# A change to a kernel

A Trainium2 kernel in raw Bass. Each change is traced through the code before it is run; then its result is given, and at the end why.

## The inputs

From the reference program:

~~~python
D_MODEL = 1024
BATCH = 1
SEQ = 128
DEPTH = 2
DEC_BATCH = 1
DEC_SEQ = 256
PAST_LEN = 128
GRID_W = 64
N_EVEN = (DEPTH + 1) // 2
N_ODD = DEPTH // 2
EPS = 1e-6
GN_EPS = 64e-5
ROPE_BASE = 10000.0
Q_BLOCK = 128
H_A = 4
DK_A = 64
DV_A = 128
ALPHA_RANK = 16
GATE_NORM = 16.0
CHUNK = 64
H_B = 8
N_B = 64
W_LORA = 64
A_LORA = 64
G_LORA = 128
H_C = 8
Q_RANK = 256
KV_RANK = 128
NOPE_C = 64
ROPE_C = 32
DV_C = 64
H_D = 4
DH_D = 64
DV_D = 128
N_EXPERTS = 16
N_GROUPS = 4
EXPERTS_PER_GROUP = N_EXPERTS // N_GROUPS
TOP_K = 2
D_FF_EXPERT = 512
MIX_WIDTH = H_A * DV_A + H_B * N_B
EVEN_SPLITS = (H_A * DK_A, H_A * DK_A, H_A * DV_A, H_A * DV_A, 2 * ALPHA_RANK,
               H_B * N_B, H_B * N_B, H_B * N_B, 2 * W_LORA, 2 * A_LORA, G_LORA)
ODD_SPLITS = (Q_RANK, KV_RANK, ROPE_C, H_D * 2 * DH_D, H_D * 2 * DH_D, H_D * DV_D)
EVEN_COLS = sum(EVEN_SPLITS)
ODD_COLS = sum(ODD_SPLITS)
kernel_name = 'hybrid_diffusion_prefix_trunk_step'
~~~

The reference program's inputs, by name, type and shape:

~~~text
x_prompt: float32 [1, 128, 1024]
x_sample: float32 [1, 256, 1024]
state_gla: float32 [1, 1, 2, 4, 64, 128]
state_rwkv: float32 [1, 1, 2, 8, 64, 64]
cache_mla_ckv: float32 [1, 1, 128, 128]
cache_mla_krope: float32 [1, 1, 128, 32]
cache_diff_k: float32 [1, 1, 4, 2, 128, 64]
cache_diff_v: float32 [1, 1, 4, 128, 128]
c: float32 [1, 1024]
c_ctx: float32 [1024]
norm_g: float32 [2, 2, 1024]
w_mod: float32 [2, 1024, 6144]
b_mod: float32 [2, 6144]
ev_w_in: float32 [1, 1024, 3488]
gla_a_up: float32 [1, 2, 16, 256]
gla_a_b: float32 [1, 2, 256]
gla_o_g: float32 [1, 128]
rw_w0: float32 [1, 2, 512]
rw_w2: float32 [1, 2, 64, 512]
rw_a0: float32 [1, 2, 512]
rw_a2: float32 [1, 2, 64, 512]
rw_g2: float32 [1, 128, 512]
rw_kk: float32 [1, 512]
rw_ka: float32 [1, 512]
rw_rk: float32 [1, 8, 64]
rw_gn_g: float32 [1, 512]
rw_gn_b: float32 [1, 512]
ev_w_out: float32 [1, 1024, 1024]
od_w_in: float32 [1, 1024, 1952]
mla_qa_g: float32 [1, 256]
mla_q_up: float32 [1, 256, 768]
mla_kva_g: float32 [1, 128]
mla_kv_up: float32 [1, 128, 1024]
mla_qn_g: float32 [1, 96]
mla_kn_g: float32 [1, 96]
diff_qn_g: float32 [1, 64]
diff_kn_g: float32 [1, 64]
diff_lam: float32 [1, 4, 64]
diff_subln_g: float32 [1, 128]
od_w_out: float32 [1, 1024, 1024]
moe_w_router: float32 [1024, 16]
moe_b_router: float32 [16]
moe_w_gate: float32 [2, 16, 1024, 512]
moe_w_up: float32 [2, 16, 1024, 512]
moe_w_down: float32 [2, 16, 512, 1024]
~~~

## The kernel

This version passes the check below. Parts that the changes do not touch are left out, as marked.

~~~python
import math
from contextlib import ExitStack
import concourse.bass as bass
from concourse import mybir
F32 = mybir.dt.float32
I32 = mybir.dt.int32
ALU = mybir.AluOpType
ACT = mybir.ActivationFunctionType
AX = mybir.AxisListType
P = 128
D = 1024
KD = D // P
TILES = 3
NTOK = TILES * P
CH = 64
# ... lines 16 to 29 left out
for _n, _w in [("ident", 128), ("fold", 2), ("one", 1), ("half", 2), ("eye", 64), ("bias", 8), ("tie", 16),
               ("lt", 128), ("le", 128), ("gt", 128), ("ge", 128),
               ("lvl0", 384), ("lvl1", 384), ("tri0", 128), ("tri1", 128), ("ones", 128),
# ... lines 33 to 41 left out
for _n, _w in [("earlier", 128), ("ones", 128), ("tri16", 256), ("pos", 16), ("rank", 16), ("key", 16), ("extra", 144), ("slots", CAP),
# ... lines 43 to 73 left out
def bc(ap, axis, n):
    a = ap.unsqueeze(axis)
    shape = list(a.shape)
    shape[axis] = n
    return a.broadcast_to(shape)
def build(nc, io, known):
    seen = {}
    count = {"pe": 0, "act": 0, "dve": 0, "pool": 0}
    with ExitStack() as ctx:
# ... lines 83 to 85 left out
        def sem(name):
            if name not in sems:
                sems[name] = ctx.enter_context(nc.semaphore(name))
            return sems[name]
        for e in count:
            sem(e)
        def tick(engine, *name):
            count[engine] += 1
            if name:
                seen[name] = (engine, count[engine])
            return sem(engine), 1
        def when(*name):
            engine, value = known.get(name, ("pe", 1)) if known is not None else ("pe", 1)
            if known and name not in known:
                raise KeyError(name)
            return sem(engine), value
# ... lines 102 to 109 left out
        PB = ctx.enter_context(nc.psum_tensor("PB", [P, 8, 512], F32))
        cst = sb("cst", NCONST)
        cols = sb("cols", NCOL)
        x = sb("x", TILES * D)
        hT = sb("hT", KD * NTOK)
        ring = sb("ring", SLOTS * CHUNK)
        gate = sb("gate", 2 * 2 * D)
        modT = sb("modT", 2 * 96)
# ... lines 118 to 122 left out
        gatek = sb("gatek", 2 * TILES)
        rows_i = ctx.enter_context(nc.sbuf_tensor("rows_i", [P, 2 * TILES], I32))
# ... lines 125 to 133 stand in the diff
        xv = x[:, :].rearrange("p (t d) -> p t d", t=TILES)
        hTv = hT[:, :].rearrange("p (k n) -> p k n", k=KD)
        slot = [ring[:, s * CHUNK:(s + 1) * CHUNK].rearrange("p (k n) -> p k n", k=KD) for s in range(SLOTS)]
        slot_dn = [ring[:, s * CHUNK:(s + 1) * CHUNK].rearrange("p (k n) -> p k n", k=KF) for s in range(SLOTS)]
        gatev = gate[:, :].rearrange("p (c s d) -> p c s d", c=2, s=2)
        mrow = gate[:, 0:D].rearrange("p (b n) -> p b n", b=2)
        scTv = scT[:, :].rearrange("p (k c) -> p k c", c=32)
        zeros = gate[:, D:2 * D]
        modTv = modT[:, :].rearrange("p (l j c) -> p l j c", l=2, c=2)
        mulAv = mulA[:, :].rearrange("p (l s k c) -> p l s k c", l=2, s=2, c=2)
        ident = C("ident")
        def carve(at):
            pos = [at]
# ... lines 147 to 153 stand in the diff
        E = take(2 * EVEN).rearrange("p (t n) -> p t n", t=2)
        rowsE = take(NROW_E)
# ... lines 156 to 162 left out
        tok = [take(4 * 512).rearrange("p (a n) -> p a n", a=4) for k in range(2)]
        tokm = tok[0]
# ... lines 165 to 168 left out
        X8 = take(512).rearrange("p (h n) -> p h n", h=8)
        XT8 = take(512).rearrange("p (h n) -> p h n", h=8)
# ... lines 171 to 177 stand in the diff
        tmpE = take(512), take(512)
        gla_gain = take(128)
        rw_gains = gate[:, 3 * D:4 * D]
        g2w = gate[:, 2 * D:2 * D + 512]
# ... lines 182 to 195 left out
        sqb = arena[:, 22352:22352 + D]
# ... lines 197 to 219 left out
        sq2 = take(2 * D).rearrange("p (b n) -> p b n", b=2)
# ... lines 221 to 239 left out
        MOD_PAIRS = {p: mods_units[u] for p, u in zip((10, 12, 14, 16, 18), (17, 21, 25, 33, 37))}
        take = carve(0)
        slots_x = take(3 * CHUNK)
        xb = take(2 * D).rearrange("p (b d) -> p b d", b=2)
# ... lines 244 to 252 left out
        yg = slots_x[:, 0:6 * D].rearrange("p (c d) -> p c d", c=6)
        htok = take(TILES * D).rearrange("p (t d) -> p t d", t=TILES)
# ... lines 255 to 270 left out
        mods_unit = {(0, 0): (0, 4), (0, 1): (0, 5), (1, 0): (0, 6), (1, 1): (0, 7), (1, 2): (0, 8), (1, 3): (0, 9)}
# ... lines 272 to 291 left out
        for i, (kind, src, name) in enumerate(stream):
# ... lines 293 to 441 left out
        def _(pool):
            def dma(dst, src, name):
                pool.dma_start(dst, src).then_inc(sem(name), 16)
            dma(cols[:, :], io["cols"], "ld_cols")
# ... lines 446 to 449 left out
            dma(rowsE, io["rows_even"].partition_broadcast(P), "ld_even")
            pool.wait_ge(*when("aup0"))
            dma(aup[32:35, :], io["rows_bias"][0:3], "ld_even")
            dma(aup[64:66, :], io["rows_bias"][3:5], "ld_even")
            for d in range(2):
                dma(aup[16 * d:16 * d + 16, 256 * d:256 * d + 256], io["gla_a_up"][d], "ld_even")
            dma(w2, io["rw_w2"], "ld_even")
            dma(a2, io["rw_a2"], "ld_even")
            dma(g2w, io["rw_g2"], "ld_gain")
            dma(rw_gains, io["rows_gain"][0:1024].partition_broadcast(P), "ld_gain")
            dma(gla_gain, io["rows_gain"][1024:1152].partition_broadcast(P), "ld_gain")
            dma(brout[:, :], io["b_router"].partition_broadcast(P), "ld_router")
            dma(wrout[:, :], io["w_router"], "ld_router")
            def mul(out, a, b, *name):
                nc.gpsimd.tensor_tensor(out, a, b, ALU.mult).then_inc(*tick("pool", *name))
            def level_blocks(g, n, q, v, lvl):
# ... lines 466 to 475 left out
                if v == 1:
# ... lines 477 to 479 left out
                    nc.gpsimd.tensor_tensor(XT, bc(C("eye"), 1, 4), XT, ALU.subtract).then_inc(*tick("pool", "XT", *w, 0))
# ... lines 481 to 495 left out
            def prep(g, n, a, name, i):
                pool.wait_ge(*when(name, g, n))
                k = tok[n % 2]
                rows = kkn[:, i, :] if a == 0 else E[:, i, ER:ER + 512]
                mul(k[:, a, :], k[:, a, :], rows, "tok" + name, g, n)
            def all_units(g):
                for n, (i, d) in enumerate(units[g]):
                    lvl = C("lvl0") if d == 0 else C("lvl1")
# ... lines 504 to 519 left out
            for d in range(2):
                dma(io["new_state_gla"][d].rearrange("h k v -> k h v"), SG[0:64, d, :, :], "st_gla")
            pool.wait_ge(*when("state_out_T"))
            for d in range(2):
                dma(io["new_state_rwkv"][d].rearrange("h v k -> v h k"), stg[64 * d:64 * d + 64, :, :], "st_rwkv")
            pool.wait_ge(sem("st_gla"), 2 * 16)
            pool.wait_ge(sem("st_rwkv"), 2 * 16)
            for d in range(2):
# ... lines 528 to 537 stand in the diff
                    pool.indirect_dma_start(xb[0:cap, b, :], None, Hd,
                                            bass.IndirectOffsetOnAxis(ap=tab[0:cap, col:col + 1], axis=0),
# ... lines 540 to 563 left out
            dma(rowsO, io["rows_odd"].partition_broadcast(P), "ld_odd")
            dma(qup, io["mla_q_up"].rearrange("(k p) n -> p k n", p=P), "ld_odd")
            dma(kvup, io["mla_kv_up"], "ld_odd")
            dma(cckv, io["cache_mla_ckv"], "ld_odd")
            dma(ckr, io["cache_mla_krope"], "ld_odd")
            for m in range(8):
# ... lines 570 to 575 stand in the diff
            for m in range(8):
                dma(io["new_dk"][m // 2, m % 2], O[:, 0, OKD + 64 * m:OKD + 64 * m + 64], "st_cache")
            for h in range(4):
# ... lines 579 to 584 stand in the diff
            reader = [None] * 8
            def claim(b, *name):
                if reader[b] is not None:
                    pe.wait_ge(*when(*reader[b]))
                reader[b] = name
            def mm(out, lhsT, rhs, start=True, stop=True, **k):
                return nc.tensor.matmul(out, lhsT, rhs, start=start, stop=stop, **k)
            def tp(out, in_, n=P):
                return nc.tensor.transpose(out, in_, ident[0:n, 0:n])
# ... lines 594 to 605 left out
            def mod_columns(l, n, bank, b, at=0):
                pe.wait_ge(*when("mrow", l, n))
                if at == 0:
                    claim(bank, "modT", l, n)
                reader[bank] = ("modT", l, n)
# ... lines 611 to 622 stand in the diff
                    ins = mm(PB[:, bank, 0:ncol], hTv[:, k, t * P:(t + 1) * P], w[:, k, 0:ncol], k == 0, k == KD - 1)
                    if k == KD // 2 and middle:
# ... lines 625 to 656 left out
            def out_projection(l):
                pe.wait_ge(sem("ld_router"), 32)
                w = [chunk_landed("outp", l, n) for n in range(2)]
                for j, t in enumerate(order[l]):
                    for b in range(2):
                        pe.wait_ge(*when("mT", l, t, b))
                    for n in range(2):
                        def middle():
                            if (l, j, n) == (0, 1, 1):
                                even_mixed_T(1, 0, 1)
# ... lines 667 to 676 stand in the diff
                            norm(l, 1, (order[l][j - 1],))
                        if j and n == 1:
# ... lines 679 to 688 left out
            def norm(l, s, tiles=range(TILES)):
                for t in tiles:
                    j = order[l].index(t) if s else t
                    pe.wait_ge(*when("xn", l, s, t))
                    for b in range(2):
                        claim(6 + b, "hT", l, s, t, b)
                        for k in range(4):
                            ins = tp(PB[:, 6 + b, 128 * k:128 * k + 128],
# ... lines 697 to 713 left out
            def lora_T(g, i):
                pe.wait_ge(*when("lora", g, i))
                claim(6 + i, "loT", g, i)
                for j, (c0, n) in enumerate([(EWL, 128), (EAA, 128), (EGL, 128), (EAL, 32)]):
                    ins = tp(PB[0:n, 6 + i, 128 * j:128 * j + 128], E[:, i, c0:c0 + n])
# ... lines 719 to 725 left out
            def gla_sums(g, n):
                i, d = units[g][n]
                inc, rest = (C("le"), C("gt")) if d == 0 else (C("ge"), C("lt"))
# ... lines 729 to 733 left out
            def totals(g, n):
# ... lines 735 to 738 left out
                for h in range(8):
                    both(lambda c, r: mm(PB[64 - 64 * c:128 - 64 * c, 1, 16 + h:17 + h], lw[r, 64 * h:64 * h + 64], C("ones")[r, 0:1]))
                for h in range(4):
                    for e in range(2):
                        ins = mm(PB[64 * e:64 * e + 64, 1, 2 * h:2 * h + 2], la[:, 64 * h:64 * h + 64], C("half"))
                ins.then_inc(*tick("pe", "totals", g, n))
            def gla_turn(g, n):
                pe.wait_ge(*when("gqk", g, n))
                claim(7, "GT", g, n)
                for a in range(2):
                    for h in range(4):
                        ins = both(lambda c, r: mm(PB[r, 7, 256 * a + 64 * h:256 * a + 64 * h + 64], tg[r, a, 64 * h:64 * h + 64],
                                                   ident[r, r]))
# ... lines 752 to 855 left out
            def levels(g, n, last):
# ... lines 857 to 881 left out
                for v in range(1, 6):
                    for q in range(2):
# ... lines 884 to 887 left out
                        if (v, q) == (1, 0):
                            mod_rows(*mods_unit[g, n], 1, 6)
# ... lines 890 to 900 left out
            def solve(g, n):
                i, d = units[g][n]
                k = tok[n % 2]
# ... lines 904 to 923 left out
                for h in range(8):
                    both(lambda c, r: mm(PB[r, 0, 64 * h:64 * h + 64], k[r, 1, 64 * h:64 * h + 64], ident[r, r], h == 0, False,
# ... lines 926 to 958 left out
            def states_T(name, src):
                claim(0, name)
                for h in range(8):
                    ins = both(lambda d, r: mm(PB[r, 0, 64 * h:64 * h + 64], src[r, h, :], ident[r, r]))
                ins.then_inc(*tick("pe", name + "_p"))
            def even_gate(g, i, bank, *reads):
                pe.wait_ge(sem("ld_gain"), 48)
                claim(bank, *reads)
                mm(PB[:, bank, :], loT[:, i, 2, :], g2w).then_inc(*tick("pe", "gm", g, i))
            def even_mixed_T(g, i, t):
                mixed_T(("omix", g, i), lambda k: (oG if k < 4 else yR)[:, i, 128 * (k % 4):128 * (k % 4) + 128], t, 0)
            def mixed_T(name, src, t, l):
                pe.wait_ge(*when(*name))
                for b in range(2):
                    claim(6 + b, "mT", l, t, b)
                    for k in range(4):
                        ins = tp(PB[:, 6 + b, 128 * k:128 * k + 128], src(4 * b + k))
                    ins.then_inc(*tick("pe", "mixT", l, t, b))
            def router(l):
                for t in range(TILES):
                    for b in range(2):
                        claim(2 * t + b, "htok_c", l, t, b)
# ... lines 981 to 987 stand in the diff
                for t in range(TILES + 1):
                    for q in range(t):
                        ins = mm(PB[:, 3, 16 * t:16 * t + 16], M("ones"), mask[:, 16 * q:16 * q + 16], q == 0,
                                 t == TILES and q == t - 1)
# ... lines 992 to 998 stand in the diff
                for j in range(6):
# ... lines 1000 to 1013 left out
            def rows_T(L, i, c, b):
# ... lines 1015 to 1018 left out
                for k in range(KD):
                    ins = tp(PB[:, k // 4, CAP * (k % 4):CAP * (k % 4) + CAP], xb[0:CAP, b, 128 * k:128 * k + 128], CAP)
# ... lines 1021 to 1049 left out
            def hidden_T(L, i, c, b, cap, ahead):
                pe.wait_ge(*steps_of(L, "hid", i, c))
                pe.wait_ge(*steps_of(L, "xT_a", i, c + ahead))
                if cap == CAP:
                    for k in range(SETS):
                        tp(PB[:, 0, CAP * k:CAP * k + CAP], hid[0:CAP, b, 128 * k:128 * k + 128], CAP)
                    for s in range(SETS):
                        ins = nc.tensor.transpose(PB[:, 0, FS - CAP + GRP * s:FS - CAP + GRP * s + GRP],
                                                  hid[CAP:P, b, 128 * s:128 * s + 128], ident[CAP:P, CAP:P])
                else:
                    for k in range(2):
                        ins = tp(PB[:, 0, 128 * k:128 * k + 128], hid[:, b, 128 * k:128 * k + 128])
# ... lines 1062 to 1122 left out
            def latents_T():
# ... lines 1124 to 1132 left out
                tp(PB[:, 5, 0:128], cckv).then_inc(*tick("pe", "cT", 3))
            def heads_up(n):
                kind, j = head_items[n]
                pe.wait_ge(*when("cqT", j if kind == "q" else [0, 3, 1, 2][j]))
                for b in range(2):
                    claim(6 + b, "raw", n)
                    if kind == "q":
# ... lines 1140 to 1145 left out
            def heads_T(n):
                pe.wait_ge(*when("heads", n))
                for b in range(2):
                    claim(4 + b, "headsT", n, b)
                    for h in range(4):
                        ins = tp(PB[0:96, 4 + b, 128 * h:128 * h + 128],
                                 hds[n % 2][:, 96 * (4 * b + h):96 * (4 * b + h) + 96])
                    ins.then_inc(*tick("pe", "heads_p", n, b))
            def pairs_T(out, t, src, b):
                claim(b, out, t)
                for h in range(4):
                    ins = tp(PB[:, b, 128 * h:128 * h + 128], src(h))
# ... lines 1158 to 1160 left out
            def attend():
# ... lines 1162 to 1179 left out
                def turn(u):
# ... lines 1181 to 1184 left out
                    for k in range(n):
                        ins = tp(PB[:, 2 + b, 128 * k:128 * k + 128], probs[:, from_ % 4, 128 * k:128 * k + 128])
# ... lines 1187 to 1204 left out
                def turn4(b):
                    pe.wait_ge(*when("prob4", b))
                    claim(2 + b % 2, "probT4", b)
                    for j in range(4):
                        ins = tp(PB[:, 2 + b % 2, 128 * j:128 * j + 128], prob4[b % 2][:, j, :])
# ... lines 1210 to 1223 left out
                for b in range(4):
# ... lines 1225 to 1227 left out
                    else:
                        scores(14 + b)
# ... lines 1230 to 1235 stand in the diff
                    for u in (2 * p + 2, 2 * p + 3):
                        if u < 48:
# ... lines 1238 to 1244 left out
                    if p in MOD_PAIRS:
                        for h in range(2):
# ... lines 1247 to 1252 stand in the diff
            for n in range(EARLY_MODS):
                for h in range(2):
# ... lines 1255 to 1262 left out
            for g, tiles in enumerate(((0,), (1, 2))):
# ... lines 1264 to 1266 left out
                def ahead(n):
# ... lines 1268 to 1272 left out
                    if g and n == 1:
                        even_mixed_T(0, 0, 0)
# ... lines 1275 to 1282 left out
                    if n == 5:
                        for i in range(len(tiles)):
# ... lines 1285 to 1290 stand in the diff
                        for ln in mods_chunk[n - 1]:
                            mod_columns(*ln, columns[n], mods_ein.index(ln) % 2)
# ... lines 1293 to 1338 left out
        def _(act):
# ... lines 1340 to 1342 left out
            def fn(out, in_, f, *name, **k):
                step(nc.scalar.activation(out, in_, f, **k), *name)
# ... lines 1345 to 1348 left out
            def copies(name, tiles, chunks, width, dst, after=None):
                bank = 0
                for n in range(chunks):
                    ncol = min(512, width - 512 * n)
                    for i in range(len(tiles)):
                        if bank % 2 == 0:
                            act.wait_ge(*when(*name, "p", n, i))
                            fn(dst[:, i, 512 * n:512 * n + ncol], PB[:, bank % 4, 0:ncol], ACT.Copy, *name, "evac", n, i)
# ... lines 1357 to 1359 left out
            def square(l, s, t, *ready):
                if ready:
                    act.wait_ge(*when(*ready))
# ... lines 1363 to 1374 stand in the diff
                    cond = 0 if t == 0 else 1
                    for k in range(4, 8):
                        fn(hTv[:, k, t * P:(t + 1) * P], PB[:, 7, 128 * (k - 4):128 * (k - 4) + 128], ACT.Identity,
                           *(("hT", l, s, t, 1) if k == 7 else ()), scale=mulAv[:, l, s, k, cond:cond + 1],
                           bias=modTv[:, l, 24 * s + k, cond:cond + 1])
# ... lines 1380 to 1382 left out
            def turned4(b):
# ... lines 1384 to 1386 left out
                fn(probT4[b % 2].rearrange("p h n -> p (h n)"), PB[:, 2 + b % 2, :], ACT.Copy, "probT4", b)
            def weights_T(u):
# ... lines 1389 to 1392 left out
                fn(probT[:, b, :, :].rearrange("p k n -> p (k n)")[:, 0:n], PB[:, 2 + b, 0:n], ACT.Copy, "probT", u)
            def heads_raw(n):
                kind, j = head_items[n]
# ... lines 1396 to 1399 left out
                if kind == "q":
                    for b in range(2):
                        fn(buf[:, 384 * b:384 * b + 384], PB[:, 6 + b, 0:384], ACT.Copy, *(("raw", n) if b else ()))
                else:
                    v = buf.rearrange("p (h n) -> p h n", h=8)
                    for b in range(2):
                        src = PB[:, 6 + b, :].rearrange("p (h n) -> p h n", h=4)
                        fn(v[:, 4 * b:4 * b + 4, 0:64], src[:, :, 0:64], ACT.Copy)
                        fn(vC[:, j, 4 * b:4 * b + 4, :], src[:, :, 64:128], ACT.Copy, *(("raw", n) if b else ()))
                    kr = ckr if j == 1 else O[:, [0, None, 1, 2][j], OKR:OKR + 32]
                    fn(v[:, :, 64:96], bc(kr, 1, 8), ACT.Copy)
                fn(hqs[n % 2], buf, ACT.Square, "hsq", n)
            def oin_copy(p):
# ... lines 1413 to 1415 left out
                fn(O[:, t, 512 * n:512 * n + ncol], PB[:, p % 4, 0:ncol], ACT.Copy, "oin", "evac", n, t)
# ... lines 1417 to 1420 left out
            def heads_out(n):
                kind, j = head_items[n]
                dst = hTv if kind == "q" else kT
                for b in range(2):
                    act.wait_ge(*when("heads_p", n, b))
                    fn(dst[0:96, 4 * b:4 * b + 4, 128 * j:128 * j + 128],
                       PB[0:96, 4 + b, :].rearrange("p (k n) -> p k n", k=4), ACT.Copy, "headsT", n, b)
            def pair_out(out, t, b):
                act.wait_ge(*when(out + "_p", t))
                dst = dqT if out == "dqT" else dkT
                fn(dst[:, :, 128 * t:128 * t + 128], PB[:, b, :].rearrange("p (k n) -> p k n", k=4), ACT.Copy, out, t)
# ... lines 1432 to 1463 left out
            def mod_row(l, n, bank, b):
                act.wait_ge(*when("modr", l, n))
                fn(mrow[:, b, :], PB[:, bank, :], ACT.Copy, "mrow", l, n)
# ... lines 1467 to 1563 left out
            def rows_copy(L, i, c, b):
                act.wait_ge(*steps_of(L, "xT_p", i, c))
                act.wait_ge(*steps_of(L, "gu", i, c - L["k"]))
                nc.scalar.activation(xT[:, b, 0:4 * CAP], PB[:, 0, 0:4 * CAP], ACT.Copy).then_inc(L["S"]["xT_a"], 1)
# ... lines 1568 to 1572 left out
            def store(L, i, c, b, row, cap):
# ... lines 1574 to 1576 left out
                nc.scalar.activation(yb[:, b, 0:n], PB[:, 6, 0:n], ACT.Copy).then_inc(L["S"]["y_a"], 1)
# ... lines 1578 to 1588 left out
            def experts(l):
                L = base_loop[l]
                rows_copy(L, None, 0, 0)
                nc.scalar.activation(xT[:, 0, 4 * CAP:8 * CAP], PB[:, 1, 0:4 * CAP], ACT.Copy).then_inc(L["S"]["xT_v"], 1)
# ... lines 1593 to 1645 left out
            for g, tiles in enumerate(((0,), (1, 2))):
# ... lines 1647 to 1651 left out
                def ahead(n):
# ... lines 1653 to 1656 left out
                    if g and n == 2:
                        act.wait_ge(*when("omix", 0, 0))
                        act.wait_ge(*when("zeros"))
                        act.dma_start(Yd[0:XROW, :].rearrange("(b p) d -> p b d", p=CAP)[SMALL:CAP, :, :], bc(zeros[SMALL:CAP, :], 1, NE))\
                            .then_inc(sem("y_zero"), 16)
                    if g and n == 5:
                        act.dma_start(Yd[XROW:ROWS, :].rearrange("(b p) d -> p b d", p=CAP), bc(zeros[0:CAP, :], 1, NX))\
                            .then_inc(sem("y_zero"), 16)
# ... lines 1665 to 1693 left out
            act.wait_ge(*when("gm", 1, 0))
            act.wait_ge(*when("even", 1, 1))
            fn(tmpE[1], PB[:, 4, :], ACT.Copy, "gmc", 1, 0)
# ... lines 1697 to 1699 left out
            for l in range(2):
                if l == 1:
# ... lines 1702 to 1726 left out
                    for p in PAIRS_AT:
                        if p - 1 in MOD_PAIRS:
                            mod_row(*MOD_PAIRS[p - 1], 5, 0)
# ... lines 1730 to 1736 left out
                            weights_T(u)
                        if p in (8, 17):
# ... lines 1739 to 1745 stand in the diff
                    modulated(l, 1, (t,))
                act.wait_ge(*when("rt", l, order[l][2]))
                fn(small[:, 128:176], PB[:, 5, 0:48], ACT.Sigmoid, "scores", l)
                for t in range(TILES):
                    for b in range(2):
                        act.wait_ge(*when("htok_p", l, t, b))
                        fn(htok[:, t, 512 * b:512 * b + 512], PB[:, 2 * t + b, :], ACT.Copy, "htok_c", l, t, b)
# ... lines 1753 to 1759 stand in the diff
                if l == 0:
                    square(1, 0, 0, "x_moe", 0, 0)
# ... lines 1762 to 1769 left out
        def _(dve):
# ... lines 1771 to 1774 left out
            def tt(out, a, b, op, *name):
                step(V.tensor_tensor(out, a, b, op), *name)
# ... lines 1777 to 1781 left out
            def cp(out, a, *name):
                step(V.tensor_copy(out, a), *name)
# ... lines 1784 to 1790 left out
            def mod_chunk(l, n, bank, at=0):
                dve.wait_ge(*when("modp", l, n))
                tt(modTv[:, l, 4 * n:4 * n + 4, :], PB[:, bank, at:at + 8].rearrange("p (j c) -> p j c", c=2),
                   bc(cols[:, COL_BM + 48 * l + 4 * n:COL_BM + 48 * l + 4 * n + 4], 2, 2), ALU.add, "modT", l, n)
                for s in range(2):
                    if n == 6 * s + 3:
# ... lines 1797 to 1815 stand in the diff
            def modulated(l, s, tiles=range(TILES)):
                for t in tiles:
                    cond = 0 if t == 0 else 1
                    dve.wait_ge(*when("xnT", l, s, t, 0))
                    for k in range(4):
                        ts(hTv[:, k, t * P:(t + 1) * P], PB[:, 6, 128 * k:128 * k + 128],
                           mulAv[:, l, s, k, cond:cond + 1], modTv[:, l, 24 * s + k, cond:cond + 1],
                           ALU.mult, ALU.add, *(("hT", l, s, t, 0) if k == 3 else ()))
            def copies(name, tiles, chunks, width, dst, after=None):
                bank = 0
                for n in range(chunks):
                    ncol = min(512, width - 512 * n)
                    for i in range(len(tiles)):
                        if bank % 2:
                            dve.wait_ge(*when(*name, "p", n, i))
                            cp(dst[:, i, 512 * n:512 * n + ncol], PB[:, bank % 4, 0:ncol], *name, "evac", n, i)
# ... lines 1832 to 1836 left out
            def lora_T(g, i):
                dve.wait_ge(*when("lora_T", g, i))
                for j, n in ((0, 128), (1, 128), (3, 32)):
                    cp(loT[0:n, i, j, :], PB[0:n, 6 + i, 128 * j:128 * j + 128])
# ... lines 1841 to 1856 left out
            def gla_att(g, n):
                tri = C("tri0" if units[g][n][1] == 0 else "tri1", 64, 64)
# ... lines 1859 to 1873 left out
            def prep(g, n, part):
                i, d = units[g][n]
                u, k = (g, n), tok[n % 2]
# ... lines 1877 to 1894 left out
            def turns(g, n):
                for j in (1, 3):
                    dve.wait_ge(*when("tT", g, n, j))
                    cp(TT[:, j, :, :].rearrange("p a n -> p (a n)"), PB[:, TURN[j], :], "TT", g, n, j)
            def gram(g, n):
                d = units[g][n][1]
                tri, lvl_t = (C("tri0"), C("lvl1")) if d == 0 else (C("tri1"), C("lvl0"))
                for q in range(2):
# ... lines 1903 to 1913 left out
                    tt(X, bc(C("eye"), 1, 4), X, ALU.subtract, "X", g, n, q, 0)
            def levels(g, n, last):
                for v in range(1, 6):
# ... lines 1917 to 1927 left out
                    if v == 1:
                        mod_chunk(*mods_unit[g, n], 6)
# ... lines 1930 to 1943 left out
            def solve(g, n, first):
                for q in range(2):
                    dve.wait_ge(*when("uu", g, n, q))
                    cp(UU[:, 4 * q:4 * q + 4, :].rearrange("p h n -> p (h n)"), PB[:, 4 + q, 0:256], "U", g, n, q)
# ... lines 1948 to 1951 left out
                tt(MT, bc(C("eye"), 1, 8), PB[:, 1, :].rearrange("p (h n) -> p h n", h=8), ALU.add, "MT", g, n)
# ... lines 1953 to 1994 left out
            def rwkv_gated(g, i, gm):
                tt(yR[:, i, :], yR[:, i, :], gm, ALU.mult, "omix", g, i)
            def mixed(l, t):
                for b in range(2):
                    dve.wait_ge(*when("mixT", l, t, b))
# ... lines 2000 to 2006 stand in the diff
                    gla_squares(1, 0, tmpE[0])
                    rwkv_centered(1, 0, tmpE[0])
                    gla_gated(1, 0)
                    mixed(0, 2)
                for j, t in enumerate(order[l]):
                    cond = 0 if t == 0 else 1
                    for n in range(2):
# ... lines 2014 to 2020 stand in the diff
                        tt(xs, xs, gated, ALU.add, *(("x_mid", l, t) if n else ()))
# ... lines 2022 to 2027 left out
                            modulated(l, 1, (order[l][j - 1],))
# ... lines 2029 to 2036 stand in the diff
                def w(n):
# ... lines 2038 to 2049 left out
                tie = bc(C("tie").rearrange("p (e j) -> p e j", e=4), 1, 12)
# ... lines 2051 to 2086 left out
                cp(cum, PB[:, 3, 48:64])
# ... lines 2088 to 2122 left out
                cp(rows_i[:, :], picked, "dst", l)
# ... lines 2124 to 2127 left out
                cp(xtab[:, NE:NE + NX], off[:, 0:NX])
                cp(xtab[:, 31:32], cum[:, 15:16])
                tt(big16, bc(rk, 1, 16), bc(M("rank"), 2, 16), ALU.is_equal)
                tt(big16, big16, bc(M("pos"), 1, 16), ALU.mult)
                red(off, big16)
                cp(xtab[:, 0:NE], off, "rows", l)
# ... lines 2134 to 2185 left out
                    for m, ln in enumerate(mods_gap):
                        mod_chunk(*ln, 4 + m % 2)
# ... lines 2188 to 2194 stand in the diff
                tt(xv[:, t, :], xv[:, t, :], y0, ALU.add, "x_moe", l, t)
            def rope(v, t, kind, nh, tmp):
                w = 32 if kind == "c" else 64
                q = w // 4
                cos = bc(C("cos" + kind, w * (t - 1), w), 1, nh)
                sin = C("sin" + kind, w * (t - 1), w).rearrange("p (a b q) -> p a b q", a=2, b=2)
# ... lines 2201 to 2216 left out
            def heads_norm(n):
                kind, j = head_items[n]
                t = j if kind == "q" else [0, 0, 1, 2][j]
# ... lines 2220 to 2223 left out
                tt(hv, hv, bc(R(rowsO, "mla_qn_g" if kind == "q" else "mla_kn_g"), 1, 8), ALU.mult)
# ... lines 2225 to 2227 left out
            def pair_norm(t, part=0):
# ... lines 2229 to 2239 left out
                if part in (2, 3):
                    b = part - 2
                    sin = C("sind", 64 * (t - 1), 64).rearrange("p (a b q) -> p a b q", a=2, b=2)
                    tt(tmp[:, :, :, b, :], w[:, :, :, 1 - b, :], bc(sin[:, :, b, :], 1, 16), ALU.mult)
                if part == 4:
                    tt(v, v, bc(C("cosd", 64 * (t - 1), 64), 1, 16), ALU.mult)
                if part == 5:
                    tt(v, v, turned, ALU.add, "dqk", t)
            def oin_copy(p):
# ... lines 2249 to 2251 left out
                cp(O[:, t, 512 * n:512 * n + ncol], PB[:, p % 4, 0:ncol], "oin", "evac", n, t)
            def odd_prepare():
# ... lines 2254 to 2265 left out
                for t in range(4):
                    dve.wait_ge(*when("cT", t))
                    if t < 3:
                        cp(cqT[:, :, t * P:(t + 1) * P], PB[:, 4 + t % 2, 0:256].rearrange("p (k n) -> p k n", k=2))
                        cp(ckT[:, [0, 2, 3][t], :], PB[:, 4 + t % 2, 256:384], "cqT", t)
                    else:
                        cp(ckT[:, 1, :], PB[:, 5, 0:128], "cqT", 3)
# ... lines 2273 to 2296 left out
            def attend():
# ... lines 2298 to 2363 left out
                for b in range(4):
# ... lines 2365 to 2367 left out
                    elif b == 3:
                        top(16)
# ... lines 2370 to 2375 stand in the diff
                for p in PAIRS_AT:
                    if p - 2 in MOD_PAIRS:
                        mod_chunk(*MOD_PAIRS[p - 2], 5)
# ... lines 2379 to 2384 left out
                    if p == 8:
                        for part in (2, 3, 4):
# ... lines 2387 to 2392 stand in the diff
                        subnorm(p // 16)
                    if p in (9, 19):
# ... lines 2395 to 2412 left out
            for g, tiles in enumerate(((0,), (1, 2))):
                if g == 0:
                    step(V.memset(loT[32:64, :, 3, :], 1.0))
                def ahead(n):
# ... lines 2417 to 2420 left out
                    if g and n in (1, 2, 3):
                        for ln in mods_chunk[n - 1]:
# ... lines 2423 to 2428 stand in the diff
                    if n == 1:
                        for i in range(len(tiles)):
# ... lines 2431 to 2449 left out
                else:
                    dve.wait_ge(sem("ld_sg"), 4 * 16)
                    dve.wait_ge(*when("state_in_p"))
                    cp(SR, PB[:, 0, :].rearrange("p (h n) -> p h n", h=8), "state_in")
# ... lines 2454 to 2464 left out
                if g == 0:
                    dve.wait_ge(*when("state_out_p"))
                    cp(stg, PB[:, 0, :].rearrange("p (h n) -> p h n", h=8), "state_out")
                    cp(small[:, 72:73], small[:, 70:71], "state_out_T")
# ... lines 2469 to 2473 left out
                    dve.wait_ge(*when("gm", 0, 0))
                    rwkv_gated(0, 0, PB[:, 7, :])
                else:
                    dve.wait_ge(*when("gm", 1, 1))
# ... lines 2478 to 2499 left out
def constants():
# ... lines 2501 to 2507 left out
    put("ident", a == b)
# ... lines 2509 to 2513 left out
    row, col = np.arange(P)[:, None] % CH, np.arange(CH)[None, :]
    pair = [(row >> (v + 1) == col >> (v + 1), (row >> v) % 2, (col >> v) % 2) for v in range(6)]
    put("lvl0", np.concatenate([near & (r == 0) & (k == 1) for near, r, k in pair], 1))
    put("lvl1", np.concatenate([near & (r == 1) & (k == 0) for near, r, k in pair], 1))
    put("tri0", np.concatenate([row < col, row <= col], 1))
    put("tri1", np.concatenate([row > col, row >= col], 1))
    put("eye", row == col)
# ... lines 2521 to 2537 left out
    for kind, dim in (("c", 32), ("d", 64)):
        half = dim // 2
        inv = (1.0 / (np.float32(10000.0) ** (np.arange(0, half, 2, dtype=np.float32) / np.float32(half)))).astype(np.float32)
        tok = np.arange(256)
# ... lines 2542 to 2614 left out
~~~

## The check

Each version is built for the chip and then run in the instruction-level simulator with its race detector on. The run must end, and the outputs must be finite and agree with the reference within bounds. A version can fail by a data race, a semaphore race, a deadlock, NaN or inf, wrong values, a read of memory that it has not written, or a refusal by the build. The simulator fills memory that was never written with NaN and refuses most reads of bytes that still belong to an earlier tile. The race detector takes semaphore waits and drains, with what follows from them, as order. Queue order serves between TensorE's matmuls and transposes, except in the row-tile case below; on another engine it does not order a compute instruction's write after an earlier compute instruction's read, whatever the distance. It also counts as data races, when nothing orders them, two engines on one PSUM bank and 32-partition quadrant, reads included; two matmuls from different row tiles of one tiling mode into one bank and quadrant; and two Pool instructions in which different Q7 cores both read or both write the same 16 partitions, the cores being counted from each operand's start partition. A wait on an engine's compute instruction covers its earlier compute instructions. Most reads of SBUF or PSUM bytes last written under another tensor's name are refused, padding included.

## Change 1, to the kernel above

~~~diff
--- before.py
+++ after.py
@@ -125,9 +125,11 @@
         xtab = ctx.enter_context(nc.sbuf_tensor("xtab", [P, 32], I32))
         tab = ctx.enter_context(nc.sbuf_tensor("tab", [P, 32], I32))
         Hd = nc.dram_tensor("tokens", (NTOK, D), F32, kind="Internal").ap()
+        Gd = nc.dram_tensor("gate_rows", (4, 2, D), F32, kind="Internal").ap()
         Yd = nc.dram_tensor("expert_out", (ROWS, D), F32, kind="Internal").ap()
         arena_words = 27240
         arena = sb("arena", arena_words)
+        grow = arena[0:16, arena_words - P:arena_words]
         def C(name, lo=0, n=None):
             s, w = _C[name]
             return cst[:, s + lo:s + (w if n is None else lo + n)]
@@ -147,7 +149,7 @@
             def take(words):
                 a = pos[0]
                 pos[0] += words
-                assert pos[0] <= arena_words, pos[0]
+                assert pos[0] <= arena_words - P, pos[0]
                 return arena[:, a:a + words]
             return take
         take = carve(0)
@@ -171,7 +173,6 @@
         T18 = take(512).rearrange("p (h n) -> p h n", h=8)
         LJ8 = take(512).rearrange("p (h n) -> p h n", h=8)
         QT, MT, SM = X8, LJ8, T18
-        diag = [t.rearrange("p a n -> p (a n)").rearrange("p (a n) -> p a n", n=512) for t in tok]
         aup = take(512)
         w2 = take(512)
         a2 = take(512)
@@ -528,10 +529,26 @@
                 for e in range(2):
                     dma(SG[64 * e:64 * e + 64, d, :, :], io["state_gla"][d].rearrange("h k v -> k h v"), "ld_sg")
                 dma(stg[64 * d:64 * d + 64, :, :], io["state_rwkv"][d].rearrange("h v k -> v h k"), "ld_sr")
+            def gates_out(l, s):
+                pool.wait_ge(*when("grow", l, s))
+                dma(Gd[2 * l + s].rearrange("c (j p) -> (c j) p", p=P), grow, "gate_stored")
+                pool.wait_ge(sem("gate_stored"), 16 * (2 * l + s + 1))
+            def gate_in(l, c, s):
+                dma(gatev[:, c, s, :], Gd[2 * l + s, c].partition_broadcast(P), f"gate{c}{s}_landed")
+            gates_out(0, 0)
+            gates_out(0, 1)
             all_units(1)
+            pool.wait_ge(*when("modp", *mods_unit[1, 3]))
+            gate_in(0, 0, 0)
+            pool.wait_ge(*when("gm", 1, 0))
+            gate_in(0, 1, 0)
             def experts(l):
                 meet(pool, "pool", f"mixer{l}")
                 dma(cmoe, io["consts_moe"], "ld_cmoe")
+                if l == 0:
+                    pool.wait_ge(sem("y_zero"), 32)
+                    gate_in(0, 0, 1)
+                    gate_in(0, 1, 1)
                 nc.gpsimd.memset(xb[0:CAP, 0, 0:XB_LOW], 0.0).then_inc(*tick("pool", "rows_zero", l))
                 L = base_loop[l]
                 def gather(b, cap, col, landed):
@@ -570,6 +587,8 @@
                 dma(cdk[:, m, :], io["cache_diff_k"][m // 2, m % 2], "ld_odd")
             for h in range(4):
                 dma(cdv[:, h, :], io["cache_diff_v"][h], "ld_odd")
+            gates_out(1, 0)
+            gate_in(1, 1, 0)
             pool.wait_ge(*when("caches"))
             dma(io["new_ckv"], O[:, 0, OCKV:OCKV + 128], "st_cache")
             dma(io["new_krope"], O[:, 0, OKR:OKR + 32], "st_cache")
@@ -579,6 +598,11 @@
                 dma(io["new_dv"][h], O[:, 0, OVD + 128 * h:OVD + 128 * h + 128], "st_cache")
             pool.wait_ge(sem("st_cache"), 14 * 16)
             nc.gpsimd.memset(small[:, 255:256], 0.0).then_inc(*tick("pool", "caches_stored"))
+            gates_out(1, 1)
+            pool.wait_ge(*when("modp", *MOD_PAIRS[18]))
+            gate_in(1, 0, 0)
+            gate_in(1, 0, 1)
+            gate_in(1, 1, 1)
             experts(1)
         @block.tensor
         def _(pe):
@@ -611,12 +635,11 @@
                 for j in range(4):
                     ins = mm(PB[:, bank, at + 2 * j:at + 2 * j + 2], mrow[:, b, 128 * j:128 * j + 128], C("fold"))
                 ins.then_inc(*tick("pe", "modp", l, n))
-            def spread_gates(l, s, ns=range(4)):
-                for n in ns:
-                    bank = 4 + 2 * s + n % 2
-                    pe.wait_ge(*when("diag", l, s, n))
-                    claim(bank, "gate", l, s, n)
-                    mm(PB[:, bank, :], C("ones"), diag[s][:, n, :]).then_inc(*tick("pe", "spread", l, s, n))
+            def gate_T(l, s, bank):
+                pe.wait_ge(*when("modT", l, 6 * s + 5))
+                claim(bank, "grow", l, s)
+                tp(PB[0:16, bank, 0:P], modTv[:, l, 24 * s + 16:24 * s + 24, :].rearrange("p j c -> p c j"))\
+                    .then_inc(*tick("pe", "grow_p", l, s))
             def block_of(name, n, t, w, ncol, bank, middle=None):
                 claim(bank, *name, "evac", n, t)
                 for k in range(KD):
@@ -667,10 +690,8 @@
                                 end("pe", "out_g1")
                         block_of(("outp", l), n, t, w[n], 512, (2 * j + n) % 4, middle)
                         seen[("outp", l, n)] = ("pe", count["pe"])
-                        if j == 0 and n == 0:
-                            spread_gates(l, 0)
-                            if l == 0:
-                                even_mixed_T(1, 1, 2)
+                        if (l, j, n) == (0, 0, 0):
+                            even_mixed_T(1, 1, 2)
                         if l and j == 0 and n == 1:
                             odd_mixed_T(2)
                         if j and n == 0:
@@ -981,7 +1002,6 @@
                         for k in range(4):
                             ins = tp(PB[:, 2 * t + b, 128 * k:128 * k + 128], hTv[:, 4 * b + k, t * P:(t + 1) * P])
                         ins.then_inc(*tick("pe", "htok_p", l, t, b))
-                spread_gates(l, 1, (0, 1))
                 pe.wait_ge(*when("mask", l))
                 claim(3, "place", l)
                 pe.wait_ge(sem("ld_cmoe"), 16 * (l + 1))
@@ -992,7 +1012,6 @@
                     if t < TILES:
                         mm(PB[:, 3, 16 * t:16 * t + 16], M("earlier"), mask[:, 16 * t:16 * t + 16], t == 0, True)
                 ins.then_inc(*tick("pe", "places", l))
-                spread_gates(l, 1, (2, 3))
             def table(l):
                 pe.wait_ge(*when("blocks", l))
                 claim(3, "table", l)
@@ -1230,6 +1249,8 @@
                     values4(b)
                     if b < 3:
                         mod_columns(*mods_units[4 * b + 1], 4, 0)
+                    else:
+                        gate_T(1, 0, 4)
                     if b < 2:
                         mod4(b + 1)
                 for p in PAIRS_AT:
@@ -1247,6 +1268,8 @@
                             mod_rows(*MOD_PAIRS[p], h, 5)
                     if p - 1 in MOD_PAIRS:
                         mod_columns(*MOD_PAIRS[p - 1], 5, 0)
+                    if p == 21:
+                        gate_T(1, 1, 5)
                     if p in PAIRS:
                         tile_pairs(PAIRS[p], 4, 5)
             pe.wait_ge(*when("scT"))
@@ -1285,6 +1308,10 @@
                             gla_rates(g, i)
                     if g and n != 1:
                         mods_beside(n)
+                    if g and n == 0:
+                        gate_T(0, 0, 7)
+                    if g and n == 3:
+                        gate_T(0, 1, 6)
                 def mods_beside(n):
                     columns = {1: 4, 2: 4, 3: 7}
                     if n in columns:
@@ -1363,12 +1390,6 @@
                 fn(sqb, xv[:, t, :], ACT.Square, "sq", l, s, t, accum_out=small[:, t:t + 1])
                 act.wait_ge(*when("var", "norm", l, s, t))
                 fn(small[:, t:t + 1], small[:, t:t + 1], ACT.Sqrt, "root", "norm", l, s, t)
-            def gate_rows(l, s):
-                if l == 0 and s == 0:
-                    act.wait_ge(sem("y_zero"), 32)
-                for n in range(4):
-                    act.wait_ge(*when("spread", l, s, n))
-                    fn(gatev[:, n // 2, s, 512 * (n % 2):512 * (n % 2) + 512], PB[:, 4 + 2 * s + n % 2, :], ACT.Copy, "gate", l, s, n)
             def modulated(l, s, tiles=range(TILES)):
                 for t in tiles:
                     act.wait_ge(*when("xnT", l, s, t, 1))
@@ -1739,7 +1760,6 @@
                             root("dd", p // 16)
                     root("dd", 2)
                     end("act", "attend")
-                gate_rows(l, 0)
                 end("act", f"mixer{l}")
                 for t in order[l]:
                     square(l, 1, t, "x_mid", l, t)
@@ -1753,7 +1773,6 @@
                     seen[("htok", l, t)] = ("act", count["act"])
                     act.wait_ge(*when("htok", l, t))
                     act.dma_start(Hd[t * P:(t + 1) * P, :], htok[:, t, :]).then_inc(sem("h_stored"), 16)
-                gate_rows(l, 1)
                 experts(l)
                 chosen(l, 0)
                 chosen(l, 1)
@@ -1797,19 +1816,19 @@
                         ng = bc(cols[:, COL_NG + 8 * (2 * l + s):COL_NG + 8 * (2 * l + s) + 8], 2, 2)
                         stt(mulAv[:, l, s, :, :], modTv[:, l, 24 * s + 8:24 * s + 16, :], 1.0, ng, ALU.add, ALU.mult,
                             "mulA", l, s)
-            def diagonals(l, s):
-                for n in range(4):
-                    col = modTv[:, l, 24 * s + 16 + 4 * (n % 2):24 * s + 20 + 4 * (n % 2), n // 2]
-                    tt(diag[s][:, n, :].rearrange("p (j n) -> p j n", j=4), bc(ident, 1, 4), bc(col, 2, P), ALU.mult,
-                       "diag", l, s, n)
+            def gate_row(l, s, bank):
+                dve.wait_ge(*when("grow_p", l, s))
+                if (l, s) != (0, 0):
+                    dve.wait_ge(sem("gate_stored"), 16 * (2 * l + s))
+                cp(grow, PB[0:16, bank, 0:P], "grow", l, s)
+            def gate_landed(l, c, s):
+                dve.wait_ge(sem(f"gate{c}{s}_landed"), 16 * (l + 1))
             def norm_rows(l, s, t, j):
                 v = small[:, t:t + 1]
                 dve.wait_ge(*when("sq", l, s, t))
                 ts(v, v, 1.0 / D, EPS, ALU.mult, ALU.add, "var", "norm", l, s, t)
                 dve.wait_ge(*when("root", "norm", l, s, t))
                 step(V.reciprocal(v, v))
-                if s:
-                    dve.wait_ge(*when("spread", l, 0, 3))
                 if j == 2:
                     dve.wait_ge(*when("xnT", l, s, order[l][0] if s else 0, 1))
                 ts(xn[:, j % 2, :], xv[:, t, :], v, None, ALU.mult, None, "xn", l, s, t)
@@ -2000,7 +2019,6 @@
                     cp(hTv[:, 4 * b:4 * b + 4, t * P:(t + 1) * P], PB[:, 6 + b, :].rearrange("p (k n) -> p k n", k=4),
                        "mT", l, t, b)
             def residual(l):
-                diagonals(l, 0)
                 if l:
                     mixed(1, 2)
                 else:
@@ -2014,7 +2032,7 @@
                         if (l, j, n) == (0, 1, 1):
                             mixed(0, 1)
                         dve.wait_ge(*when("outp", l, "p", n, t))
-                        dve.wait_ge(*when("gate", l, 0, 2 * cond + n))
+                        gate_landed(l, cond, 0)
                         tt(gated, PB[:, (2 * j + n) % 4, :], gatev[:, cond, 0, 512 * n:512 * n + 512], ALU.mult,
                            "outp", l, "evac", n, t)
                         xs = xv[:, t, 512 * n:512 * n + 512]
@@ -2029,8 +2047,6 @@
                     if j == 2:
                         end("dve", f"mixer{l}")
                     norm_rows(l, 1, t, j)
-                    if j == 0:
-                        diagonals(l, 1)
                 modulated(l, 1, order[l][2:])
             def route(l):
                 at = [0]
@@ -2188,7 +2204,7 @@
             def combine(l, t):
                 dve.wait_ge(*when("chosen0", l, t))
                 dve.wait_ge(sem(f"combined{t}"), 32 * (l + 1))
-                dve.wait_ge(*when("gate", l, 1, 3))
+                gate_landed(l, 0 if t == 0 else 1, 1)
                 y0, y1 = yg[:, t, :], yg[:, 3 + t, :]
                 stt(y0, y1, gatek[:, 3 + t:4 + t], y0, ALU.mult, ALU.add)
                 tt(y0, y0, gatev[:, 0 if t == 0 else 1, 1, :], ALU.mult)
@@ -2370,6 +2386,8 @@
                     out4(b)
                     if b < 3:
                         mod_chunk(*mods_units[4 * b + 1], 4)
+                    else:
+                        gate_row(1, 0, 4)
                     for part in (2 * b, 2 * b + 1):
                         pair_norm(1 + part // 6, part % 6)
                 squares(0)
@@ -2387,6 +2405,8 @@
                             pair_norm(2, part)
                     if p == 9:
                         pair_norm(2, 5)
+                    if p == 22:
+                        gate_row(1, 1, 5)
                     if p == 17:
                         squares(1)
                     if p in (8, 18):
@@ -2423,6 +2443,10 @@
                             mod_chunk(*ln, {1: 4, 2: 4, 3: 7}[n])
                     if g and n == 0:
                         mixed(0, 0)
+                    if g and n == 1:
+                        gate_row(0, 0, 7)
+                    if g and n == 4:
+                        gate_row(0, 1, 6)
                     if n in (1, 2):
                         for i in range(len(tiles)):
                             dve.wait_ge(*when("ein", g, "evac", n, i))
~~~

### Trace

1. The diff, in order.
 - It adds DRAM `Gd` (4,2,1024) and `grow = arena[0:16, last 128 words]`. The `take` limit drops by 128 words and `diag` goes.
 - Pool gains `gates_out` (grow to Gd, `gate_stored` +16, wait) and `gate_in` (Gd broadcast into `gatev[:, c, s, :]`, semaphores `gate{c}{s}_landed`). Calls are placed around `all_units(1)`, in `experts` and before `experts(1)`.
 - PE swaps `spread_gates` for `gate_T`. It is called at b = 3 (bank 4), p = 21 (bank 5), g=1 n=0 (bank 7) and g=1 n=3 (bank 6).
 - ACT loses `gate_rows`, including its `y_zero` wait.
 - DVE swaps `diagonals` for `gate_row` and `gate_landed`. The calls are at b = 3, p = 22, g=1 n=1 (bank 7) and g=1 n=4 (bank 6). `norm_rows` loses a wait on `spread`.

2. Layout of the transpose. `modTv[:, l, 24*s+16:24*s+24, :]` as "p c j" has 2*8 = 16 columns, row c*8+j. `Gd[...]` as "(c j) p" has 16 rows of 128, also row c*8+j. Row c then holds 1024 features in the order 128j+p, so `Gd[2l+s, c]` is the right gate row. The output sits at `PB[0:16, bank, 0:128]`, 512 bytes, inside one bank. The stationary operand has a stepped free pattern; the Trainium skill does not forbid one for fp32.

3. Gate bytes and their other tenants. `mrow` is gate 0:D (c=0, s=0), `zeros` D:2D (0,1), `g2w` 2D:2D+512 (1,0) and `rw_gains` 3D:4D (1,1).
 - `gate_in(0,0,0)` waits for `modp` of `mods_unit[1,3]` = (0,9), the last printed layer-0 unit read of `mrow`.
 - `gate_in(0,1,0)` waits for `gm` (1,0). Whether `gm` (1,1) is issued earlier on PE is in left-out lines.
 - `gate_in(0,0,1)` waits for `y_zero` 32, so the readers of `zeros` are done.
 - `gate_in(0,1,1)` follows `meet` on mixer0, past the last `rwkv_scaled`.

4. Does losing ACT's `y_zero` wait expose Yd? Pool waits for `y_zero` 32 before it issues any expert gather. An expert result exists only after a gather has landed, so each store follows the zeroing through that chain.

5. `grow` reuse. `gate_row(0,1)` waits `gate_stored` >= 16, (1,0) waits 32 and (1,1) waits 48. Pool itself waits 16, 32, 48, 64 after each store. One DMA is in flight on this semaphore at a time, so a full count means landed data. The reads of Gd come after the store's wait as well.

6. Layer 1. The printed mods are units 1, 5, 9 and five `MOD_PAIRS`, eight chunks, leaving four earlier ones of the twelve. In natural order chunks 4, 5, 6 are complete before b = 3, which suits `modT(1,5)`; chunk 11 comes with pair 18, before p = 21. `gate_in(1,0,0)` waits for `modp` of `MOD_PAIRS[18]`, the last user of `mrow`. `gate_in(1,0,1)` and `(1,1,1)` follow `grow(1,1)`, which DVE writes after the layer-0 combines.

7. Now bank 7 at g = 1, PE side. At n = 0, `gate_T(0, 0, 7)` waits for `modT(0,5)`, made in unit (0,1) of g = 0. `claim(7, "grow", 0, 0)` then sets `reader[7] = ("grow", 0, 0)`, and the transpose raises `grow_p`.
 At n = 1, `even_mixed_T(0, 0, 0)` runs `mixed_T`. For b = 0 it claims bank 6 and ticks `mixT(0,0,0)`. For b = 1 it runs `claim(7, "mT", 0, 0, 1)`. With `reader[7]` equal to `("grow", 0, 0)`, this emits `pe.wait_ge(*when("grow", 0, 0))`. The tick `mixT(0,0,1)` stands behind that wait.

8. DVE side of the same pair. At n = 0, `if g and n == 0: mixed(0, 0)`. `mixed` does `dve.wait_ge(*when("mixT", l, t, b))` for b = 0 and then b = 1. Only at n = 1 does DVE run `gate_row(0, 0, 7)`, whose `cp(grow, ...)` is the tick `("grow", 0, 0)`.
 So DVE waits for `mixT(0,0,1)` before it can reach the copy, while PE waits for the copy before issuing the transposes that give `mixT(0,0,1)`. Both queues are in order, and neither instruction can be overtaken.

9. Can something between break this cycle? `mods_beside(1)` uses bank 4 and does not change `reader[7]`. An unseen claim of bank 7 between n = 0 and n = 1 would itself wait on `("grow", 0, 0)`, so PE would only stop sooner. The one escape is that PE issues the n = 0 hook after the n = 1 transposes. The call sites are among the left-out lines; a chunk loop with rising n gives n = 0 first. On DVE, both lines stand in one printed `ahead(n)`, so `mixed` at 0 precedes `gate_row` at 1.

10. Did the code before the change have this cycle? Bank 7's previous reader was a g = 0 consumer, such as the `gm(0,0)` read in `rwkv_gated(0, 0, PB[:, 7, :])`. That is complete on DVE before `mixed(0,0)`, so the PE claim passed.

11. The other new pair, bank 6. PE `gate_T(0,1,6)` at n = 3 claims after `loT(1,0)`, and DVE copies at n = 4. DVE's `gate_stored` wait needs Pool past its state stores, which depend on g = 0 work and on `grow(0,0)`. Apart from step 8 this closes. A later `gla_rates` claim of bank 6 comes from a PE hook at n = 5, with the DVE copy at n = 4, so the order is consistent there.

12. Space. Only the 128-word tail of the arena is reserved, and the sum of takes is not printed. `sqb` ends at 23376, below 27112.

13. Weighing. The layouts, the `grow` reuse and most gate tenants close. Steps 7 and 8 give a cross wait between PE and DVE over bank 7 that does not depend on timing, given rising hook order. The forecast is a deadlock early in g = 1, before any gate row is stored. The left-out order of `gm` (1,0) and (1,1) is a lesser doubt, and it would be met later.

Verdict before the run: it deadlocks (chance of passing: 17 in 100).

### Result

The version was refused by the build.

~~~text
AssertionError: matmul: the stationary operand (lhsT) lowers to [[192, 128], [1, 2], [2, 8]], which must be a [K, M] pattern with exactly one free dimension (got 3 dims including the partition dim); slice or rearrange lhsT so its free dims merge (the compiler back end: "RHS AP can only have one free dimension")
  line 734, in project: after(n)
  line 1312, in ahead: gate_T(0, 0, 7)
  line 641, in gate_T: tp(PB[0:16, bank, 0:P], modTv[:, l, 24 * s + 16:24 * s + 24, :].rearrange("p j c -> p c j"))\
  line 617, in tp: return nc.tensor.transpose(out, in_, ident[0:n, 0:n])
~~~

## Trying a fix

The message refuses the stationary operand of `tp` in `gate_T(0, 0, 7)`: after the partition dim [192, 128] it keeps [1, 2] and [2, 8]. `modTv` stores j outside c, so c steps 1 and j steps 2; the added rearrange to "p c j" puts c outside, and the two cannot merge. Step 2 allowed this pattern. In stored order the 16 words are one dim, giving transposed rows 2j+c. The repair here carries that order through DRAM: `Gd` becomes (4, 8, 2, P), the store stays 16 whole rows, and `gate_in` picks c on the DRAM side, which avoids splitting SBUF partitions. `gate_T` serves all four calls. Steps 7 and 8 also found a cycle on bank 7, hidden by the refusal; with `gate_T(0, 0, 7)` left at n = 0, `gate_row(0, 0, 7)` has to precede `mixed(0, 0)` on DVE.

~~~diff
--- before.py
+++ after.py
@@ -126,5 +126,5 @@
         tab = ctx.enter_context(nc.sbuf_tensor("tab", [P, 32], I32))
         Hd = nc.dram_tensor("tokens", (NTOK, D), F32, kind="Internal").ap()
-        Gd = nc.dram_tensor("gate_rows", (4, 2, D), F32, kind="Internal").ap()
+        Gd = nc.dram_tensor("gate_rows", (4, KD, 2, P), F32, kind="Internal").ap()
         Yd = nc.dram_tensor("expert_out", (ROWS, D), F32, kind="Internal").ap()
         arena_words = 27240
@@ -532,8 +532,9 @@
             def gates_out(l, s):
                 pool.wait_ge(*when("grow", l, s))
-                dma(Gd[2 * l + s].rearrange("c (j p) -> (c j) p", p=P), grow, "gate_stored")
+                dma(Gd[2 * l + s].rearrange("j c p -> (j c) p"), grow, "gate_stored")
                 pool.wait_ge(sem("gate_stored"), 16 * (2 * l + s + 1))
             def gate_in(l, c, s):
-                dma(gatev[:, c, s, :], Gd[2 * l + s, c].partition_broadcast(P), f"gate{c}{s}_landed")
+                dma(gatev[:, c, s, :].rearrange("p (j n) -> p j n", j=KD), Gd[2 * l + s, :, c, :].partition_broadcast(P),
+                    f"gate{c}{s}_landed")
             gates_out(0, 0)
             gates_out(0, 1)
@@ -639,5 +640,5 @@
                 pe.wait_ge(*when("modT", l, 6 * s + 5))
                 claim(bank, "grow", l, s)
-                tp(PB[0:16, bank, 0:P], modTv[:, l, 24 * s + 16:24 * s + 24, :].rearrange("p j c -> p c j"))\
+                tp(PB[0:16, bank, 0:P], modTv[:, l, 24 * s + 16:24 * s + 24, :].rearrange("p j c -> p (j c)"))\
                     .then_inc(*tick("pe", "grow_p", l, s))
             def block_of(name, n, t, w, ncol, bank, middle=None):
@@ -2443,7 +2444,6 @@
                             mod_chunk(*ln, {1: 4, 2: 4, 3: 7}[n])
                     if g and n == 0:
+                        gate_row(0, 0, 7)
                         mixed(0, 0)
-                    if g and n == 1:
-                        gate_row(0, 0, 7)
                     if g and n == 4:
                         gate_row(0, 1, 6)
~~~

The operand now lowers to one free dim of 16 contiguous words. Row 2j+c of `grow` goes to `Gd[2l+s, j, c]`, and reading fixed c gives features 128j+p. DVE frees bank 7 before it waits for `mixT`; `gate_T(0, 0, 7)` needs no later DVE work. New risks are `partition_broadcast` of a two-dim DRAM pattern and 512-byte runs. The left-out order of `gm` (1,0) and (1,1), or of the pair hooks in layer 1, may hide another fault. Chance of passing: 66 in 100.

The patched version passed the check.

The run confirms that the patched version builds and passes; it was not run on a chip. The patch cures the refused operand and adds no wait. The reorder on bank 7 was never tested alone, and the cycle it removes rests on left-out call sites, which the try did not say. Nothing of the change is given up. For the reorder, PE's `gate_T(0, 0, 7)` could perhaps follow `even_mixed_T(0, 0, 0)` at n == 1 instead; that order was not run, and it too rests on the left-out call sites.

## Why change 1 failed

Outside DoubleRow, a stationary operand must reduce to one free dimension; the build's message gives the rule. The two free dims here would merge only where the outer step equals the inner count times the inner step, 8 * 2 = 16. Before the change `spread_gates` passed `C("ones")`, plain adjacent columns, and `modTv` reached no TensorE operand there. For bank 7, a claim must not wait for a read that its engine's queue places behind a wait for that claim's own output.

On a chip. The build refuses this version, so no program exists and nothing reaches a chip.

The trace in hindsight. Step 2 went wrong. It worked out the row order c*8+j correctly, then called the operand "a stepped free pattern" and closed on nothing forbidding one. It treated c and j as a single stepped dimension. Writing the steps out from the printed view of `modT` would have shown two free dims, in the one operand that needed a legality check.

The deadlock of steps 7 and 8 would be a second fault; no run showed it. It holds if the left-out call sites run the hooks with rising n. The patched version does not have it: DVE copies `grow` before it enters `mixed(0, 0)`, so PE's claim of bank 7 no longer depends on a DVE instruction behind that wait. Step 13 ranked this wait first, though the build refuses the operand before any instruction runs.

To carry over. When a change feeds a rearranged view to a TensorE transpose or as `lhsT`, write out its [step, count] pairs and check that the free dims merge into one. If the order of the dims is changed to make them merge, recompute which output row each consumer reads, and carry that order through every store and load on the way.
